# A change to a kernel

A Trainium2 kernel in raw Bass. Each change is traced through the code before it is run; then its result is given, and at the end why.

## The inputs

From the reference program:

~~~python
D_MODEL = 1024
BATCH = 1
SEQ = 512
DEPTH = 1
DEC_BATCH = 8
DEC_SEQ = 16
PAST_LEN = 256
CHUNK = 64
WINDOW = 128
N_BACK = WINDOW // CHUNK
ATTN_WIDTH = D_MODEL // 2
HEAD_DIM = 64
N_HEADS = ATTN_WIDTH // HEAD_DIM
N_KV_HEADS = 2
Q_PER_KV = N_HEADS // N_KV_HEADS
KV_WIDTH = N_KV_HEADS * HEAD_DIM
SSM_WIDTH = D_MODEL - ATTN_WIDTH
SSM_GROUP = 16
SSM_GROUPS = SSM_WIDTH // SSM_GROUP
SSM_STATE = 64
PROJ_WIDTH = ATTN_WIDTH + 2 * KV_WIDTH + SSM_WIDTH
N_EXPERT_GROUPS = 4
EXPERTS_PER_GROUP = 8
N_EXPERTS = N_EXPERT_GROUPS * EXPERTS_PER_GROUP
TOP_K = 2
D_EXPERT = D_MODEL // 2
EPS = 1e-6
NEG = -1e30
kernel_name = 'hymba_swa_sink_s5_hmoe_stream_step'
~~~

The reference program's inputs, by name, type and shape:

~~~text
x_prompt: float32 [1, 512, 1024]
x_sample: float32 [8, 16, 1024]
cache_k: float32 [1, 8, 128, 2, 64]
cache_v: float32 [1, 8, 128, 2, 64]
state_ssm_re: float32 [1, 8, 32, 64]
state_ssm_im: float32 [1, 8, 32, 64]
g_norm_mix: float32 [1, 1024]
w_in: float32 [1, 1024, 1280]
attn_sinks: float32 [1, 8]
ssm_a_re: float32 [1, 32, 64]
ssm_a_im: float32 [1, 32, 64]
ssm_log_dt: float32 [1, 32]
ssm_b_re: float32 [1, 32, 64, 16]
ssm_b_im: float32 [1, 32, 64, 16]
ssm_c_re: float32 [1, 32, 16, 64]
ssm_c_im: float32 [1, 32, 16, 64]
ssm_d: float32 [1, 512]
w_glu: float32 [1, 512, 512]
b_glu: float32 [1, 512]
g_attn_out: float32 [1, 512]
g_ssm_out: float32 [1, 512]
w_out: float32 [1, 1024, 1024]
g_norm_ffn: float32 [1, 1024]
w_router_group: float32 [1, 1024, 4]
b_router_group: float32 [1, 4]
w_router_expert: float32 [1, 1024, 32]
b_router_expert: float32 [1, 32]
w_exp_gate: float32 [1, 32, 1024, 512]
w_exp_up: float32 [1, 32, 1024, 512]
w_exp_down: float32 [1, 32, 512, 1024]
g_final: float32 [1024]
~~~

## The kernel

This version passes the check below. Parts that the changes do not touch are left out, as marked.

~~~python
from contextlib import ExitStack
import numpy as np
import concourse.bass as bass
from concourse import mybir
F32 = mybir.dt.float32
BF16 = mybir.dt.bfloat16
I32 = mybir.dt.int32
U32 = mybir.dt.uint32
ALU = mybir.AluOpType
ACT = mybir.ActivationFunctionType
AX = mybir.AxisListType
P = 128
D = 1024
SEQ = 512
NB, LS = 8, 16
TOK = SEQ + NB * LS
NT = TOK // P
KD = D // P
HD = 64
NKV, QPK = 2, 4
WIN = 128
NK = WIN + LS
G, GC, NS = 32, 16, 64
R = G // 2
T = 8
NC = TOK // T
NCP = SEQ // T
W = 512
GB = W // P
# ... lines 30 to 32 left out
TT = 64
KH = DE // P
# ... lines 35 to 41 stand in the diff
MAGIC = 1.5 * 2.0 ** 23
TWO_PI = (6.28125, 0.0019350051879882812, 3.019916050561733e-07)
def build(nc, a, o):
    with ExitStack() as ctx:
# ... lines 46 to 49 left out
        slot = [sb(f"slot{i}", [P, 12288]) for i in range(2)]
# ... lines 51 to 54 left out
        sum_w = slot[0][:, 0:4096].rearrange("p (r i m) -> p r i m", r=R, i=2)
        conv_w = slot[0][:, 4096:8192].rearrange("p (g m) -> p g m", g=G)
        out_tab = slot[0][:, 8192:12288].rearrange("p (r i t c) -> p r i t c", r=R, i=2, t=T)
        bp = conv_w.rearrange("p (r i) (s c) -> p r i s c", i=2, s=T)
        tab_tmp = [slot[0][:, 8192 + 2048 * i:10240 + 2048 * i] for i in range(2)]
        u_stage = slot[0][:, 0:2560].rearrange("p (b s n) -> p b s n", b=GB, s=T)
        rot_tmp = [slot[0][:, 1024 * i:1024 * i + 1024].rearrange("p (r n) -> p r n", r=R)
                   for i in range(3)]
        w_u = slot[1][:, 0:4096].rearrange("p (k n) -> p k n", k=KD)
        w_qkv = slot[1][:, 4096:10240].rearrange("p (k n) -> p k n", k=KD)
# ... lines 65 to 70 stand in the diff
        decay = slot[0][:, 3072:4096].rearrange("p (r n) -> p r n", r=R)
        x_t = reg_h.rearrange("p (k t) -> p k t", k=KD)
        spare = slot[0][:, 2560:3584]
        states = reg_h[:, 0:2560].rearrange("p (r i n) -> p r i n", r=R, i=2)
        mix_sq = reg_h[:, 0:2560].rearrange("p (b t) -> p b t", b=GB)
        dec_tmp = reg_h[:, 4608:5120].rearrange("p (i r b) -> p i r b", i=4, r=R)
        skip_tmp = reg_h[0:GC, 4608:5120].rearrange("p (g c) -> p g c", g=G)
        y_t = reg_h[:, 2560:5120].rearrange("p (b t) -> p b t", b=GB)
        mix_t = y_t
        roll = [reg_h[:, 2560 + 1024 * i:3584 + 1024 * i].rearrange("p (r n) -> p r n", r=R) for i in range(2)]
        x_sq = reg_x.rearrange("p (k t) -> p k t", k=KD)
        u_c = reg_x[:, 0:2560].rearrange("p (g n) -> p g n", g=G)
        y_g = reg_x[:, 0:2560].rearrange("p (b t) -> p b t", b=GB)
        attn_t = reg_x[:, 2560:5120].rearrange("p (h t) -> p h t", h=QPK)
        q_t = reg_f[:, 0:2560].rearrange("p (h t) -> p h t", h=QPK)
        kd_t = reg_f[:, 2560:3712].rearrange("p (b n) -> p b n", b=NB)
        v_old = reg_f[:, 3712:4736].rearrange("p (b n) -> p b n", b=NB)
        resid = reg_f.rearrange("p (i n) -> p i n", i=NT)
        k_t = sb("k_t", [P, TOK])
        kv_row = sb("kv_row", [P, NT, 256])
        sums = sb("sums", [P, 2, R, NC])
        sums_f = sums[:].rearrange("p i r n -> p (i r n)")
        v_t = sums_f[:, 1920:2560]
        v_new = sums[0:LS, 0].rearrange("p r n -> p (r n)")[:, 0:NB * P].rearrange("p (b n) -> p b n", b=NB)
        kv_f = kv_row[:].rearrange("p i n -> p (i n)")
        rstd_row = sb("rstd_row", [P, TOK])
        probs = sb("probs", [P, 2, 1024])
# ... lines 98 to 103 stand in the diff
        a_re, a_im = tables[:, 0:R], tables[:, R:2 * R]
        ssm_b, ssm_c = [tables[:, 2 * R + 2 * R * GC * n:2 * R + 2 * R * GC * (n + 1)]
                        .rearrange("p (i r c) -> p i r c", i=2, r=R) for n in range(2)]
        av_sqr = tables[:, 2 * R:2 * R + 512]
        h0 = tables[:, 2 * R + 4 * R * GC:TABLES].rearrange("p (i r b) -> p i r b", i=2, r=R)
        bbar = sb("bbar", [P, 2, R, GC])
        bbar_f = bbar[:].rearrange("p i r c -> p (i r c)")
        pw = sb("pw", [P, 2, T, R])
        prep = sb("prep", [P, 32, R])
        h_last = sb("h_last", [P, 2, R])
        h_dec = sb("h_dec", [P, 2, R, NB])
# ... lines 115 to 117 left out
        before = sb("before", [P, P])
# ... lines 119 to 125 left out
        skip = sb("skip", [GC, G])
# ... lines 127 to 130 left out
        stat = sb("stat", [P, 8, NT])
# ... lines 132 to 134 left out
        both, place, le_m = [kv_f[:, 640 + 160 * n:800 + 160 * n].rearrange("p (i e) -> p i e", i=NT)
                             for n in range(3)]
# ... lines 137 to 165 left out
        gate_m = [slot[0][:, 0:4096], slot[1][:, 0:4096], band[:, 4096:8192], band[:, 0:4096]]
        up_m = [slot[0][:, 4096:8192], slot[1][:, 4096:8192], band[:, 8192:12288]]
        down_m = [slot[0][:, 8192:12288], slot[1][:, 8192:12288], band[:, 12288:16384]]
        gate_w, up_w = [halves(x) for x in gate_m], [halves(x) for x in up_m]
        down_w = [[x[:, D * k:D * k + D] for k in range(KH)] for x in down_m]
        pp = [ctx.enter_context(nc.psum_tensor(f"pair{i}", [P, 2, 512], F32)) for i in range(4)]
# ... lines 172 to 182 left out
        got = [slot[0][:, 2048 * i:2048 * i + 2048].rearrange("p (k n) -> p k n", k=2) for i in range(NT)]
        fin = [slot[1][:, 1024 * i:1024 * i + 1024] for i in range(NT)]
        u_scr = nc.dram_tensor("u_scr", [W, T, NC], F32).ap()
        y_scr = nc.dram_tensor("y_scr", [W, T, NC], F32).ap()
# ... lines 187 to 189 left out
        names = """
            in_cols in_tables in_small in_x0 in_x1 in_x2 in_x3 in_w_u in_w_k in_w_qkv in_w_att in_attn in_resid in_rows
            out_w
            y_kept y_shift decay_used streams_ready hf_kept idx_ps idx_ready y_moved row_in gu_half sg_half h_half ht_half htc_half hid_seen row_asked
# ... lines 194 to 208 stand in the diff
        got_in = [s[f"got{i}"] for i in range(NT)]
        def logits(i):
            return pp[3][:, 1, 256:256 + NR] if i == 2 else pp[3][:, 0, NR * i:NR * i + NR]
        block = ctx.enter_context(nc.Block())
        def tiles_of(eng, e):
            first = eng.value_load(first_i[0:1, bass.ds(e, 1)], min_val=0, max_val=TILES_MAX - 1)
            end = eng.value_load(first_i[0:1, bass.ds(e + 1, 1)], min_val=1, max_val=TILES_MAX)
            return first, end
        gate_v, up_v, down_v = a["w_exp_gate"], a["w_exp_up"], a["w_exp_down"]
        @block.sync
        def _(sp):
# ... lines 220 to 229 left out
            sp.dma_start(v_old, a["cache_v"].rearrange("b k n -> k b n")).then_inc(s["in_attn"], 16)
            sp.wait_ge(s["proj_ps"], 6)
            sp.dma_start(w_att, a["w_out"][:, 0:GB]).then_inc(s["in_w_att"], 16)
            for b in range(GB):
                sp.wait_ge(s["u_out"], b + 1)
                sp.dma_start(u_scr[b * P:(b + 1) * P], u_stage[:, b]).then_inc(s["u_stored"], 16)
            sp.wait_ge(s["u_stored"], 16 * GB)
            sp.wait_ge(s["rstd_ps"], 1)
            us = u_scr.rearrange("(g c) s n -> s c g n", c=GC)
            for t in range(T):
                sp.dma_start(u_c[GC * t:GC * t + GC], us[t]).then_inc(s["u_in"], 16)
            sp.wait_ge(s["kv_out"], 3)
            for n, name in enumerate(("k", "v")):
                sp.dma_start(o[f"new_{name}_prompt"], kv_row[:, NT - 2, P * n:P * n + P])\
                    .then_inc(s["cache_out"], 16)
                for b in range(NB):
                    sp.dma_start(o[f"new_{name}_sample"][b, WIN - LS:WIN, :],
                                 kv_row[LS * b:LS * b + LS, NT - 1, P * n:P * n + P]).then_inc(s["cache_out"], 16)
                sp.dma_start(o[f"new_{name}_sample"][:, 0:WIN - LS, :], a[f"cache_{name}"][:, LS:WIN, :])\
# ... lines 249 to 251 left out
            for t in range(T):
                sp.dma_start(conv_w[GC * t:GC * t + GC, :, GC * t:P], kern[0:GC, :, 0:P - GC * t])\
                    .then_inc(s["conv_in"], 16)
            rows_of = lambda x: x.rearrange("(i p) n -> p i n", p=P)
            sp.wait_ge(s["sc_ps"], 16)
            sp.wait_ge(s["streams_ready"], 1)
            sp.dma_start(resid[:, 0:2], rows_of(a["x_rows"])[:, 0:2]).then_inc(s["in_resid"], 16)
            sp.wait_ge(s["conv_in"], 16 * T)
            sp.dma_start(w_ssm, a["w_out"][:, GB:KD]).then_inc(s["out_w"], 16)
            sp.wait_ge(s["states_done"], 3)
# ... lines 262 to 273 stand in the diff
                sp.dma_start(gate_m[g], gate_v[e]).then_inc(gate_in[g], 16)
            def load_up(q, e):
                sp.dma_start(up_m[q], up_v[e]).then_inc(up_in[q], 16)
# ... lines 277 to 283 stand in the diff
            sp.wait_ge(s["av_ps"], NT)
            sp.dma_start(resid[:, 2:NT], rows_of(a["x_rows"])[:, 2:NT]).then_inc(s["in_resid"], 16)
            sp.dma_start(w_r, a["w_router"].rearrange("(p k) n -> p k n", k=KD)).then_inc(s["in_rows"], 16)
# ... lines 287 to 292 stand in the diff
            load_up(1, 1)
            for i in range(NT - 1):
                sp.wait_ge(s["op_out"], NT + i + 1)
                sp.dma_start(rows_of(resid_scr)[:, i], resid[:, i, :]).then_inc(s["resid_kept"], 16)
                sp.wait_ge(s["ffn_done"], i + 1)
                sp.dma_start(hf_rows[i], hf[i]).then_inc(s["hf_kept"], 16)
            sp.wait_ge(s["op_ps"], 2 * NT)
            load_gate(1, 1)
            load_gate(2, 2)
            sp.wait_ge(s["op_out"], 2 * NT)
            sp.dma_start(rows_of(resid_scr)[:, NT - 1], resid[:, NT - 1, :]).then_inc(s["resid_kept"], 16)
# ... lines 304 to 312 left out
            load_gate(3, 3)
            sp.wait_ge(s["pos_done"], 1)
            def load_expert(n, e, more):
# ... lines 316 to 318 left out
                if more:
                    load_gate((n + 1) % 4, e + 1)
# ... lines 321 to 330 left out
            sp.dma_start(resid, rows_of(resid_scr)).then_inc(s["resid_back"], 16)
# ... lines 332 to 340 left out
            sp.wait_ge(s["cache_out"], 16 * 2 * (NB + 2))
        @block.gpsimd
        def _(pool):
# ... lines 344 to 386 left out
            pool.sem_inc(s["pow_ready"], 1)
# ... lines 388 to 415 left out
            for n in range(1, GB):
                pool.wait_ge(s["mixsq_done"], n + 1)
# ... lines 418 to 436 left out
            with pool.Fori(0, NE) as e:
                first, end = tiles_of(pool, e)
                pool.wait_ge(s["base_step"], e + first + 1)
# ... lines 440 to 487 left out
        def _(pe):
# ... lines 489 to 518 left out
            def chunk_sums(h):
# ... lines 520 to 522 left out
                for j in range(4):
                    r = 4 * q + j
                    for m in range(2):
                        ins = pe.matmul(pp[2][HD * m:HD * m + HD, i, NC * j:NC * j + NC],
                                        sum_w[:, r, i, HD * m:HD * m + HD], u_c[:, 2 * r + m, :],
                                        start=True, stop=True)
                ins.then_inc(s["sum_ps"], 1)
            def kernels(q):
                if q >= 1:
                    pe.wait_ge(s["kern_out"], 2 * q)
                for j in range(4):
                    r = 4 * q + j
                    for table, out in ((ssm_c, slice(P * j, P * j + GC)), (None, slice(P * j + GC, P * j + P))):
                        for i in range(2):
                            for m in range(2):
                                rows = slice(HD * m, HD * m + HD)
                                right = out_tab[rows, r, i, 0:T - 1, :] if table is None else table[rows, i, r, :]
                                ins = pe.matmul(pp[2][0:GC, m, out], bbar[rows, i, r, :], right,
                                                start=i == 0, stop=i == 1)
# ... lines 542 to 552 stand in the diff
                        for m in range(2):
                            rows = slice(HD * m, HD * m + HD)
                            ins = pe.matmul(out[m], out_tab[rows, r, i].rearrange("p t c -> p (t c)"),
# ... lines 556 to 561 stand in the diff
                    ins = pe.transpose(pp[3][:, n // 4, P * (n % 4):P * (n % 4) + P], x[:, P * i:P * i + P], ident[:])
                ins.then_inc(s["kv_ps"], 1)
            def scores(n):
# ... lines 565 to 571 left out
                for h in range(2):
                    for v in range(NKV):
                        rows = slice(HD * v, HD * v + HD)
                        ins = pe.matmul(sc[:, 2 * v + h, lo:256], q_t[rows, 2 * hp + h, P * m:P * m + P],
                                        k_t[rows, P * (m - 1) + lo:P * (m + 1)], start=True, stop=True)
                        if h == 1:
                            ins.then_inc(s["sc_ps"], 1)
            def turn_probs(n):
# ... lines 580 to 582 left out
                if n >= 1:
                    pe.wait_ge(s["pt_out"], n)
                pr = soft[n % 3].rearrange("p (h n) -> p h n", h=QPK)
                for kt in range(0 if m else 1, 2):
                    for h in range(QPK):
                        ins = pe.transpose(pp[1][:, kt, P * h:P * h + P], pr[:, h, P * kt:P * kt + P], ident[:])
                ins.then_inc(s["pt_ps"], 1)
            def weighted(m):
                pe.wait_ge(s["pt_out"], 2 * m + 2)
                if m >= 1:
                    pe.wait_ge(s["attn_done"], m)
                first = 0 if m else 1
                for kt in range(first, 2):
                    for v in range(NKV):
                        ins = pe.matmul(pp[3][HD * v:HD * v + HD, 0, :],
                                        kv_row[:, m - 1 + kt, P + HD * v:P + HD * v + HD],
                                        turned[kt][:, 512 * v:512 * v + 512], start=kt == first, stop=kt == 1)
                ins.then_inc(s["av_ps"], 1)
            def squares(m):
                pe.wait_ge(s["av_sq"], m + 1)
                if m == NT - 1:
                    pe.wait_ge(s["rs_done"], 1)
                sq = rstd_row if m == NT - 1 else av_sqr
                for h in range(QPK):
# ... lines 607 to 624 stand in the diff
            pe.matmul(pp[2][:, 0, :], ones[:], x_sq[:, 0, 0:SEQ], start=True, stop=True)
            pe.matmul(pp[2][:, 1, 0:P], ones[:], x_sq[:, 0, SEQ:TOK], start=True, stop=True).then_inc(s["rstd_ps"], 1)
# ... lines 627 to 633 left out
            for n in range(8):
                if n < 3:
                    project(7 + n)
                elif n == 3:
                    for q in range(4):
                        turn_bp(q)
                elif n == 4:
                    pe.wait_ge(s["bp_out"], 8)
                    pe.wait_ge(s["u_in"], 16 * T)
                    for h in range(8):
                        chunk_sums(h)
                elif n < 7:
# ... lines 646 to 661 left out
            pe.wait_ge(s["attn_done"], 2)
            pe.wait_ge(s["sc_read"], 8)
            pe.wait_ge(s["pt_out"], 8)
            for t in range(2):
                for n in range(2):
                    out_project(t, n)
            pe.wait_ge(s["conv_in"], 16 * T)
            pe.wait_ge(s["kern_out"], 8)
            pe.wait_ge(s["states_done"], 3)
            for q in range(4):
# ... lines 672 to 713 stand in the diff
            for n in range(GB):
                if n == 1:
                    squares(NT - 1)
                if n >= 2:
                    pe.wait_ge(s["sig_done"], n - 1)
                for k in range(GB):
                    if n == 0:
                        pe.wait_ge(s["gelu_done"], k + 1)
                    pe.matmul(pp[n % 2][:, 0, :], w_glu[:, k, P * n:P * n + P], y_g[:, k, 0:512],
                              start=k == 0, stop=k == GB - 1)
                    ins = pe.matmul(pp[n % 2][:, 1, 0:P], w_glu[:, k, P * n:P * n + P], y_g[:, k, 512:TOK],
                                    start=k == 0, stop=k == GB - 1)
                ins.then_inc(s["glu_ps"], 1)
            def router_turn(i):
                pe.wait_ge(s["op_out"], NT + i + 1)
                if i >= 1:
                    pe.wait_ge(s["xf_out"], i)
                for k in range(KD):
                    ins = pe.transpose(pp[0][:, k // 4, P * (k % 4):P * (k % 4) + P], resid[:, i, k:D:KD],
                                       ident[:])
                ins.then_inc(s["xf_tr"], 1)
            def router(i):
                pe.wait_ge(s["xf_out"], i + 1)
                xf = probs[:, i % 2].rearrange("p (k t) -> p k t", k=KD)
                if i == 0:
                    pe.wait_ge(s["w_r_done"], 1)
                elif i == 3:
                    pe.wait_ge(s["lg_read"], 1)
                to = logits(i)
                for k in range(KD):
# ... lines 744 to 760 stand in the diff
                                        ones[:, 0:1], start=True, stop=True)
                    ins.then_inc(s["ssq_ps"], 1)
# ... lines 763 to 793 left out
            def expert(n, e, rounds):
                g, q, e_n = n % 4, n % 3, n
                gates, loads = rounds * 3 + (n // 4 + 1), rounds * 4 + (n // 3 + 1)
                first, end = tiles_of(pe, e)
# ... lines 798 to 838 left out
            pe.wait_ge(s["diag_done"], 1)
# ... lines 840 to 844 left out
            for n, i in enumerate(by_pe):
# ... lines 846 to 850 left out
                ins.then_inc(s["summed"], 1)
        @block.scalar
        def _(act):
# ... lines 854 to 874 left out
            def bp_copy(h):
                act.wait_ge(s["bp_tr"], h + 1)
                act.copy(sum_w[:, 2 * h:2 * h + 2], pp[2][:, h % 2, :].rearrange("p (r i m) -> p r i m", r=2, i=2))\
                    .then_inc(s["bp_out"], 1)
            def sum_copy(h):
                q, i = h // 2, h % 2
                act.wait_ge(s["sum_ps"], h + 1)
                act.copy(sums[:, i, 4 * q:4 * q + 4, :],
                         pp[2][:, i, 0:4 * NC].rearrange("p (r n) -> p r n", r=4)).then_inc(s["sum_out"], 1)
            kv = kern[0:GC].rearrange("p (r m) n -> p r m n", m=2)
            def kern_copy(h):
                q, m = h // 2, h % 2
                act.wait_ge(s["kern_ps"], h + 1)
                act.copy(kv[:, 4 * q:4 * q + 4, m, :],
                         pp[2][0:GC, m, :].rearrange("p (r n) -> p r n", r=4)).then_inc(s["kern_out"], 1)
            uv = u_c.rearrange("p (r m) n -> p r m n", m=2)
            def ssm_copy(h):
# ... lines 892 to 898 stand in the diff
                for h in range(rows):
                    dst, x = src(h)
# ... lines 901 to 903 left out
            def pt_copy(n):
                act.wait_ge(s["pt_ps"], n + 1)
                if n < 8:
                    for kt in range(0 if n >= 2 else 1, 2):
                        ins = act.copy(turned[kt].rearrange("p (v u n) -> p v u n", v=2, u=2)[:, :, n % 2],
                                       pp[1][:, kt, :].rearrange("p (v n) -> p v n", v=2))
# ... lines 910 to 917 stand in the diff
                return lambda h: (pr[:, h, lo:256], pr[:, h, lo:256])
            def stream(j):
                pr = soft[(8 + j) % 3][:, 0:3 * NK].rearrange("p (b n) -> p b n", b=3)
                sc = pp[0][:, j % 2, 0:3 * NK].rearrange("p (b n) -> p b n", b=3)
                return lambda b: (pr[:, b, :], sc[:, b, :])
            def square_out(m):
                act.wait_ge(s["av_ps"], m + 1)
# ... lines 925 to 927 left out
            def rs_root(n, part):
                act.wait_ge(s["rs_done"], n + 1)
                act.activation(part, part, ACT.Sqrt).then_inc(s["rs_act"], 1)
            exps(0, QPK, unit(0))
            exps(1, QPK, unit(1))
            for n in range(8):
                if n == 3:
                    act.wait_ge(s["u_stored"], 16 * GB)
                    act.wait_ge(s["rot_done"], 1)
                    for h in range(8):
                        bp_copy(h)
                elif n == 4:
                    for h in range(8):
                        sum_copy(h)
                elif 5 <= n < 7:
# ... lines 943 to 948 left out
                    square_out(n // 2)
# ... lines 950 to 970 stand in the diff
            for n in range(GB):
                act.wait_ge(s["glu_ps"], n + 1)
                act.activation(mix_sq[:, n, 0:512], pp[n % 2][:, 0, :], ACT.Sigmoid, bias=b_glu[:, n:n + 1])
                act.activation(mix_sq[:, n, 512:TOK], pp[n % 2][:, 1, 0:P], ACT.Sigmoid, bias=b_glu[:, n:n + 1])\
                    .then_inc(s["sig_done"], 1)
# ... lines 976 to 981 stand in the diff
                act.activation(stat[:, 4, i:i + 1], stat[:, 4, i:i + 1], ACT.Sqrt).then_inc(s["ffn_sqrt"], 1)
            for i in range(NT):
                act.wait_ge(s["op_out"], NT + i + 1)
                act.activation(sums_f[:, 0:D], resid[:, i, :], ACT.Square, accum_out=stat[:, 3, i:i + 1])\
# ... lines 986 to 991 left out
                act.copy(probs[:, i % 2], pp[0][:].rearrange("p b n -> p (b n)")).then_inc(s["xf_out"], 1)
# ... lines 993 to 1003 left out
            with act.Fori(0, NE) as e:
                first, end = tiles_of(act, e)
                with act.Fori(first, end) as w:
# ... lines 1007 to 1011 left out
                    act.copy(hid_t[:, 0:2], htp[0].rearrange("p (k t) -> p k t", k=2)).then_inc(s["htc_half"], 1)
                    act.wait_ge(s["ht_ready"], w + 1)
                    act.copy(hid_t[:, 2:4], htp[1].rearrange("p (k t) -> p k t", k=2)).then_inc(s["ht_copied"], 1)
                    act.wait_ge(s["y_ready"], w + 1)
                    act.wait_ge(s["y_kept"], 16 * w + 48)
                    act.copy(y_out, yp).then_inc(s["y_copied"], 1)
            for i in range(NT):
                if i in by_pe:
                    act.wait_ge(s["summed"], i // 2 + 1)
                else:
                    act.wait_ge(s["fin_sq"], i // 2 + 1)
                act.activation(fin[i], by_pe[i] if i in by_pe else resid[:, i, :], ACT.Square, accum_out=stat[:, 5, i:i + 1])\
                    .then_inc(s["fin_ss"], 1)
                act.wait_ge(s["fin_ms"], i + 1)
                act.activation(stat[:, 6, i:i + 1], stat[:, 6, i:i + 1], ACT.Sqrt).then_inc(s["fin_sqrt"], 1)
        @block.vector
        def _(dve):
# ... lines 1029 to 1033 left out
            tt, ts, stt = dve.tensor_tensor, dve.tensor_scalar, dve.scalar_tensor_tensor
# ... lines 1035 to 1061 left out
            ins.then_inc(s["sq_sum"], 1)
# ... lines 1063 to 1078 left out
            def proj_out(n):
                dve.wait_ge(s["proj_ps"], n + 1)
                t = pp[n % 2] if n < 6 else pp[2]
                if n >= 6:
# ... lines 1083 to 1085 left out
                    tt(out[:, NCP:NC, :], t[:, 1, 0:P].rearrange("p (n s) -> p n s", s=T),
                       rstd_row[:, SEQ:TOK].rearrange("p (n s) -> p n s", s=T), ALU.mult).then_inc(s["u_out"], 1)
# ... lines 1088 to 1134 left out
            def step_table(i):
                t1, t2 = [x[:, 0:R * (T - 1) * GC].rearrange("p (r s c) -> p r s c", r=R, s=T - 1) for x in tab_tmp]
                pr, pi = [pw[:, n, 1:T, :].rearrange("p s r -> p r s").unsqueeze(3).to_broadcast([P, R, T - 1, GC])
# ... lines 1138 to 1148 left out
            def rotations(first, end):
                re, im = rot
                if first == 0:
                    step(dve.memset(re[:, :, 0:1], 1.0))
                    step(dve.memset(im[:, :, 0:1], 0.0))
                    dve.wait_ge(s["pow_ready"], 1)
# ... lines 1155 to 1220 left out
            def before_exp(n, rows, src, sink):
# ... lines 1222 to 1230 left out
                ts(neg, m, -1.0, None, ALU.mult).then_inc(s["neg_done"], 1)
# ... lines 1232 to 1239 left out
            def masked(n):
                m, hp = n // 2, n % 2
                lo = 0 if m else P
                pr = soft[n % 3].rearrange("p (h n) -> p h n", h=QPK)[:, :, lo:256]
                sc = pp[0][:].rearrange("p b (h n) -> p (b h) n", h=2)[:, :, lo:256]
                dve.wait_ge(s["sc_ps"], 2 * n + 2)
                if n >= 3:
                    dve.wait_ge(s["pt_ps"], n - 2)
                tt(pr, sc, mask[:, lo:256].unsqueeze(1).to_broadcast([P, QPK, 256 - lo]), ALU.add)\
                    .then_inc(s["sc_read"], 1)
                dve.wait_ge(s["sc_read"], n + 1)
                before_exp(n, QPK, pr, sink_row[:].rearrange("p (v u h) -> p v u h", v=2, u=2)[:, :, hp])
            def unit_out(n):
                lo = 0 if n >= 2 else P
                pr = soft[n % 3].rearrange("p (h n) -> p h n", h=QPK)
                after_exp(n, QPK, lambda h: pr[:, h, lo:256])
            def attn_out(m):
# ... lines 1257 to 1262 left out
                else:
                    for h in range(QPK):
                        ins = ts(attn_t[:, h, SEQ:TOK].rearrange("p (b t) -> p b t", b=NB),
                           src.rearrange("p (b h t) -> p b h t", b=NB, h=QPK)[:, :, h, :],
                           g_attn[:, h:h + 1], None, ALU.mult)
                ins.then_inc(s["attn_done"], 1)
            def group_norm(n, part, sums_of):
                dve.wait_ge(s["ssq_ps"], (NT - 1, NT, NT + 1)[n])
                ts(part, sums_of, 1.0 / W, EPS, ALU.mult, ALU.add).then_inc(s["rs_done"], 1)
                dve.wait_ge(s["rs_act"], n + 1)
# ... lines 1273 to 1280 stand in the diff
            kv_rows()
            proj_out(6)
            masked(1)
            rotations(0, 4)
            for n in range(8):
# ... lines 1286 to 1292 left out
                if n == 1:
                    rotations(4, 6)
                    dve.sem_inc(s["rot_done"], 1)
                elif n in (3, 4):
# ... lines 1297 to 1299 left out
                elif n == 6:
# ... lines 1301 to 1303 left out
            group_norm(0, stat[:, 1, 0:NT - 1], pp[3][:, 1, 0:NT - 1])
            dve.wait_ge(s["in_resid"], 16)
            op_out(0)
            op_out(1)
            def stream_in(j):
                nb = min(3, NB - 3 * j)
                n = 8 + j
                dve.wait_ge(s["sc_ps"], n + 9)
                sc = pp[0][:, j % 2, 0:nb * NK].rearrange("p (b n) -> p b n", b=nb)
                dve.wait_ge(s["pt_ps"], n - 2)
                before_exp(n, nb, sc, None)
            def stream_out(j):
                pr = soft[(8 + j) % 3][:, 0:3 * NK].rearrange("p (b n) -> p b n", b=3)
                after_exp(8 + j, min(3, NB - 3 * j), lambda b: pr[:, b, :])
            stream_in(0)
            stream_in(1)
            stream_out(0)
            stream_in(2)
# ... lines 1322 to 1328 stand in the diff
            for n in range(GB):
                dve.wait_ge(s["sig_done"], n + 1)
                tt(mix_t[:, n, :].rearrange("p (n t) -> p t n", t=T), y_g[:, n, :].rearrange("p (t n) -> p t n", t=T),
# ... lines 1332 to 1337 stand in the diff
                ts(stat[:, 4, i:i + 1], stat[:, 3, i:i + 1], 1.0 / D, EPS, ALU.mult, ALU.add).then_inc(s["ffn_ms"], 1)
                dve.wait_ge(s["ffn_sqrt"], i + 1)
                step(dve.reciprocal(stat[:, 4, i:i + 1], stat[:, 4, i:i + 1]))
                if i == NT - 1:
# ... lines 1342 to 1348 stand in the diff
            def route(lo, hi):
                r, n = slice(lo, hi), hi - lo
                bc = lambda x, m: x.unsqueeze(2).to_broadcast([P, n, m])
                dve.wait_ge(s["lg_ps"], hi)
                for i in range(lo, hi):
                    ins = stt(logit[:, i], logits(i), stat[:, 4, i:i + 1], b_r[:], ALU.mult, ALU.add)
                ins.then_inc(s["lg_read"], 1)
                dve.wait_ge(s["lg_read"], {0: 1, 2: 2, 3: 3}[lo])
# ... lines 1357 to 1382 left out
                step(stt(chosen, rt[:, 0, r].unsqueeze(1).to_broadcast([P, 2, n]), float(EPG), chosen,
# ... lines 1384 to 1389 left out
                for i in range(lo, hi):
                    ins = tt(tiles_before[:, i + 1], tiles_before[:, i], both[:, i], ALU.add)
                    if i < NT - 1:
# ... lines 1393 to 1403 stand in the diff
                        route(2, 3)
                    ffn_norm(i)
# ... lines 1406 to 1410 left out
            step(stt(place, pl, 1.0, both, ALU.add, ALU.mult))
            step(ts(place_e[:, :, 0].rearrange("p e i -> p i e"), place, -1.0, None, ALU.add))
            step(dve.tensor_copy(place_e[:, :, 1].rearrange("p e i -> p i e"), pair[:, 1]))
            def selection(place_of):
                tt(sel, iota_t[:].unsqueeze(1).to_broadcast([P, NT, P]),
                   place_of[:, 0].unsqueeze(2).to_broadcast([P, NT, P]), ALU.is_equal)
                stt(tok_id[:, :, 2], place_of[:, 1], 2.0, tok_4[:], ALU.mult, ALU.add).then_inc(s["sel_ready"], 1)
# ... lines 1418 to 1455 left out
            with dve.Fori(0, NE) as e:
                first, end = tiles_of(dve, e)
# ... lines 1458 to 1474 left out
            def mean_square(i):
                dve.wait_ge(s["fin_ss"], i + 1)
                ts(stat[:, 6, i:i + 1], stat[:, 5, i:i + 1], 1.0 / D, EPS, ALU.mult, ALU.add).then_inc(s["fin_ms"], 1)
# ... lines 1478 to 1485 left out
            ins.then_inc(s["diag_done"], 1)
# ... lines 1487 to 1563 left out
~~~

## The check

Each version is built for the chip and then run in the instruction-level simulator with its race detector on. The run must end, and the outputs must be finite and agree with the reference within bounds. A version can fail by a data race, a semaphore race, a deadlock, NaN or inf, wrong values, a read of memory that it has not written, or a refusal by the build. The simulator fills memory that was never written with NaN and refuses most reads of bytes that still belong to an earlier tile. The race detector takes semaphore waits and drains, with what follows from them, as order. Queue order serves between TensorE's matmuls and transposes, except in the row-tile case below; on another engine it does not order a compute instruction's write after an earlier compute instruction's read, whatever the distance. It also counts as data races, when nothing orders them, two engines on one PSUM bank and 32-partition quadrant, reads included; two matmuls from different row tiles of one tiling mode into one bank and quadrant; and two Pool instructions in which different Q7 cores both read or both write the same 16 partitions, the cores being counted from each operand's start partition. A wait on an engine's compute instruction covers its earlier compute instructions. Most reads of SBUF or PSUM bytes last written under another tensor's name are refused, padding included.

## Change 1, to the kernel above

~~~diff
--- before.py
+++ after.py
@@ -35,7 +35,8 @@
 TILES_MAX = 2 * TOK // TT + NE
 EPS = 1e-6
 SCALE = HD ** -0.5
-OP_PAIR = (0, 1, 2, 0, 2, 1, 2, 1, 2, 1)
+OP_PAIR = (0, 1, 1, 2, 2, 1, 2, 1, 2, 1)
+TILE2_AT = (3, 4, 6, 8, 10, 12, 13, 15)
 TABLES = 2 * R + 4 * R * GC + 2 * R * NB
 MASKED = -1e30
 NO_ROW = 4096.0
@@ -65,6 +66,7 @@
         w_att = slot[1][:, 4096:8192].rearrange("p (k n) -> p k n", k=GB)
         w_ssm = slot[1][:, 0:4096].rearrange("p (k n) -> p k n", k=GB)
         w_glu = slot[1][:, 8192:10240].rearrange("p (k n) -> p k n", k=GB)
+        held = slot[0][:, 0:1024]
         rot = [slot[1][:, 8192 + 1024 * i:9216 + 1024 * i].rearrange("p (r n) -> p r n", r=R)
                for i in range(2)]
         kern = slot[1][:, 0:4096].rearrange("p (g m) -> p g m", g=G)
@@ -98,6 +100,7 @@
         soft = [probs[:, 0], probs[:, 1], slot[1][:, 10240:11264]]
         probs_t = band[:, 15360:16384]
         turned = [probs_t, slot[1][:, 11264:12288]]
+        late = [turned[0], turned[1], turned[0]]
         bp_buf = sb("bp_buf", [P, 1024])
         q_z = bp_buf[:].rearrange("p (b v h t) -> p b v h t", b=NB, v=NKV, h=QPK)
         tables = sb("tables", [P, TABLES])
@@ -194,15 +197,16 @@
             const_done dve_step pool_step sq_done rstd_ps rstd_act rstd_done xg_done proj_ps proj_out
             kv_ps kv_out u_out u_stored u_in prep_act prep_dve bbar_done bp_ready bp_tr bp_out
             out_tab_done kern_ps kern_out conv_zero kern_done conv_in sum_ps sum_out states_done y_ps
-            y_out_done y_stored y_in gelu_done glu_ps sig_done mix_done mixsq_done sc_ps neg_done
+            y_out_done gelu_done glu_ps sig_done mix_done mixsq_done sc_ps neg_done
             exp_done norm_done pt_ps pt_out av_ps av_sq attn_done attn_z vnew_in states_out cache_out
             ssq_ps rs_act rs_done op_ps op_out ffn_sq ffn_done xf_tr xf_out lg_ps lg_out route_act
             pair_done place_ps pos_done mixsum_done weighed resid_kept resid_back down_part sel_ready
             xt_ready xt_copied gu_ready sg_ready h_ready ht_ready ht_copied y_ready
             y_copied fin_out fin_sq fin_ms fin_sqrt fin_done sc_read base_step place_ready rows_done
-            pow_ready ffn_ms ffn_sqrt fin_ss diag_done summed sq_sum rot_done w_r_done lg_read""".split()
+            pow_ready ffn_ms ffn_sqrt fin_ss diag_done summed sq_sum rot_done w_r_done lg_read held_done""".split()
         names += [f"{n}_in{q}" for n, held in (("gate", 4), ("up", 3), ("down", 3)) for q in range(held)]
         names += [f"got{i}" for i in range(NT)]
+        names += [f"y_stored{q}" for q in range(4)] + [f"y_in{q}" for q in range(4)]
         s = {n: sem(n) for n in names}
         gate_in, up_in, down_in = [[s[f"{n}_in{q}"] for q in range(held)]
                                    for n, held in (("gate", 4), ("up", 3), ("down", 3))]
@@ -262,12 +266,19 @@
             sp.dma_start(w_glu, a["w_glu"].rearrange("(k p) n -> p k n", p=P)).then_inc(s["out_w"], 16)
             for b in range(NB):
                 sp.dma_start(v_new[:, b, :], kv_row[LS * b:LS * b + LS, NT - 1, P:256]).then_inc(s["vnew_in"], 16)
-            sp.wait_ge(s["y_out_done"], 8)
             ys = y_scr.rearrange("(g c) t n -> t c g n", c=GC)
-            for t in range(T):
-                sp.dma_start(ys[t], u_c[GC * t:GC * t + GC]).then_inc(s["y_stored"], 16)
-            sp.wait_ge(s["y_stored"], 16 * T)
-            sp.dma_start(y_t, y_scr.rearrange("(b p) t n -> p b (t n)", p=P)).then_inc(s["y_in"], 16)
+            y_rows_of = y_scr.rearrange("(b p) t n -> p b (t n)", p=P)
+            def y_back(q):
+                sp.wait_ge(s[f"y_stored{q}"], 16 * T)
+                sp.dma_start(y_t[:, q], y_rows_of[:, q]).then_inc(s[f"y_in{q}"], 16)
+            for q in range(4):
+                sp.wait_ge(s["y_out_done"], 2 * q + 2)
+                for t in range(T):
+                    sp.dma_start(ys[t][:, 8 * q:8 * q + 8], u_c[GC * t:GC * t + GC, 8 * q:8 * q + 8])\
+                        .then_inc(s[f"y_stored{q}"], 16)
+                if q >= 1:
+                    y_back(q - 1)
+            y_back(3)
             sp.dma_start(o["state_prompt"], h_last[:]).then_inc(s["states_out"], 16)
             sp.dma_start(o["state_sample"], h_dec[:]).then_inc(s["states_out"], 16)
             def load_gate(g, e):
@@ -277,7 +288,6 @@
             def load_down(q, e):
                 sp.dma_start(down_m[q], down_v[e]).then_inc(down_in[q], 16)
             sp.wait_ge(s["y_ps"], 8)
-            load_gate(0, 0)
             load_up(0, 0)
             load_down(0, 0)
             hf_rows = hf_scr.rearrange("(i p h) n -> i p (h n)", p=P, h=2)
@@ -287,6 +297,8 @@
             sp.dma_start(gf[:], a["g_norm_ffn"].rearrange("o (p k) -> (o p) k", k=KD)).then_inc(s["in_rows"], 16)
             sp.dma_start(g_ffn[:], a["g_norm_ffn"].to_broadcast((P, D))).then_inc(s["in_rows"], 16)
             sp.dma_start(g_fin[:], a["g_final"].to_broadcast((P, D))).then_inc(s["in_rows"], 16)
+            sp.wait_ge(s["op_out"], 4)
+            load_gate(0, 0)
             sp.wait_ge(s["glu_ps"], GB)
             sp.dma_start(down_m[1][:, 0:2048], down_v[1][:, 0:2048]).then_inc(s["down_part"], 16)
             sp.wait_ge(s["op_ps"], NT)
@@ -542,11 +554,13 @@
                                 if j == 3 and table is None and i == 1:
                                     ins.then_inc(s["kern_ps"], 1)
             def ssm_out(q):
-                if q >= 1:
-                    pe.wait_ge(s["y_out_done"], 2 * q)
+                if q == 1:
+                    pe.wait_ge(s["op_out"], 1)
+                elif q >= 2:
+                    pe.wait_ge(s["y_out_done"], 2 * (q - 1))
                 for j in range(4):
                     r = 4 * q + j
-                    out = [pp[2][:, m, NC * j:NC * j + NC] for m in range(2)]
+                    out = [pp[2 - 2 * (q % 2)][:, m, NC * j:NC * j + NC] for m in range(2)]
                     for m in range(2):
                         pe.matmul(out[m], conv_w[:, 2 * r + m, :], u_c[:, 2 * r + m, :], start=True, stop=False)
                     for i in range(2):
@@ -556,6 +570,9 @@
                                             states[rows, r, i, :], start=False, stop=i == 1)
                             if j == 3 and i == 1:
                                 ins.then_inc(s["y_ps"], 1)
+                    if r in TILE2_AT:
+                        d = TILE2_AT.index(r)
+                        out_step(2, d // 4, d % 4)
             def turn_kv():
                 pe.wait_ge(s["proj_out"], 6)
                 for n, (x, i) in enumerate([(v_t, i) for i in range(NT)] + [(k_t, NT - 2), (k_t, NT - 1)]):
@@ -607,18 +624,28 @@
                     ins = pe.matmul(pp[3][:, 1, m:m + 1], sq[:, P * h:P * h + P], ones[:, 0:1],
                                     start=h == 0, stop=h == QPK - 1)
                 ins.then_inc(s["ssq_ps"], 1)
-            def out_project(t, n):
+            def out_step(t, n, k):
                 i, m = t % NT, t // NT
                 left = (attn_t, mix_t)[m]
-                if n == 0 and t >= 2:
-                    earlier = [u + 1 for u in range(t) if OP_PAIR[u] == OP_PAIR[t]]
-                    if earlier:
-                        pe.wait_ge(s["op_out"], earlier[-1])
+                if n == 0 and k == 0:
+                    if t == 2:
+                        pe.wait_ge(s["op_out"], 2)
+                        pe.wait_ge(s["attn_done"], 3)
+                    elif t == 3:
+                        pe.wait_ge(s["y_out_done"], 6)
+                        pe.wait_ge(s["attn_done"], 4)
+                    elif t == 4:
+                        pe.wait_ge(s["op_out"], 4)
+                        pe.wait_ge(s["attn_done"], NT)
+                    elif t >= 6:
+                        pe.wait_ge(s["op_out"], t - 1)
+                ins = pe.matmul(pp[OP_PAIR[t]][:, n, :], left[:, k, P * i:P * i + P],
+                                (w_att, w_ssm)[m][:, k, 512 * n:512 * n + 512], start=k == 0, stop=k == GB - 1)
+                if n == 1 and k == GB - 1:
+                    ins.then_inc(s["op_ps"], 1)
+            def out_project(t, n):
                 for k in range(GB):
-                    ins = pe.matmul(pp[OP_PAIR[t]][:, n, :], left[:, k, P * i:P * i + P],
-                                    (w_att, w_ssm)[m][:, k, 512 * n:512 * n + 512], start=k == 0, stop=k == GB - 1)
-                if n == 1:
-                    ins.then_inc(s["op_ps"], 1)
+                    out_step(t, n, k)
             pe.wait_ge(s["in_w_k"], 16)
             project(0)
             pe.wait_ge(s["sq_sum"], 1)
@@ -672,42 +699,59 @@
                 ssm_out(q)
             pe.wait_ge(s["streams_ready"], 1)
             pe.wait_ge(s["in_attn"], 32)
-            pe.wait_ge(s["op_out"], 2)
-            for j in range(3):
-                bs = range(3 * j, min(3 * j + 3, NB))
-                if j == 2:
+            def sample_scores(j):
+                if j == 0:
                     pe.wait_ge(s["y_out_done"], 8)
-                    out_project(2, 0)
+                elif j == 2:
                     pe.wait_ge(s["exp_done"], 9)
-                for b in bs:
+                for b in range(3 * j, min(3 * j + 3, NB)):
                     ins = pe.matmul(pp[0][:, j % 2, NK * (b - 3 * j):NK * (b - 3 * j) + NK],
                                     q_z[:, b].rearrange("p v h t -> p (v h t)"), kd_t[:, b, :], start=True, stop=True)
                 ins.then_inc(s["sc_ps"], 1)
-            for j in range(3):
-                bs = range(3 * j, min(3 * j + 3, NB))
+            def sample_turn(j):
                 n = 8 + j
+                if j == 0:
+                    pe.wait_ge(s["held_done"], 1)
                 pe.wait_ge(s["norm_done"], n + 1)
                 pe.wait_ge(s["pt_out"], n)
-                pr = soft[(8 + j) % 3][:, 0:3 * NK].rearrange("p (b n) -> p b n", b=3)
-                for b in bs:
+                pr = soft[n % 3][:, 0:3 * NK].rearrange("p (b n) -> p b n", b=3)
+                for b in range(3 * j, min(3 * j + 3, NB)):
                     c = P * (b - 3 * j)
                     pe.transpose(pp[1][:, 0, c:c + P], pr[:, b - 3 * j, 0:WIN], ident[:])
                     ins = pe.transpose(pp[1][0:LS, 1, c:c + P], pr[:, b - 3 * j, WIN:NK], ident[:])
                 ins.then_inc(s["pt_ps"], 1)
-                if j == 1:
-                    out_project(2, 1)
-                pe.wait_ge(s["pt_out"], n + 1)
+            def sample_weighted(j):
+                pe.wait_ge(s["pt_out"], 9 + j)
                 if j == 0:
                     pe.wait_ge(s["attn_done"], NT - 1)
                     pe.wait_ge(s["vnew_in"], 16 * NB)
-                for b in bs:
+                for b in range(3 * j, min(3 * j + 3, NB)):
                     for v in range(NKV):
                         c = P * (b - 3 * j) + HD * v
                         t = pp[3][HD * v:HD * v + HD, 0, HD * b:HD * b + HD]
-                        pe.matmul(t, v_old[:, b, HD * v:HD * v + HD], probs_t[:, c:c + HD], start=True, stop=False)
-                        ins = pe.matmul(t, v_new[:, b, HD * v:HD * v + HD], probs_t[0:LS, 512 + c:512 + c + HD],
+                        pe.matmul(t, v_old[:, b, HD * v:HD * v + HD], late[j][:, c:c + HD], start=True, stop=False)
+                        ins = pe.matmul(t, v_new[:, b, HD * v:HD * v + HD], late[j][0:LS, 512 + c:512 + c + HD],
                                         start=False, stop=True)
-            ins.then_inc(s["av_ps"], 1)
+                if j == 2:
+                    ins.then_inc(s["av_ps"], 1)
+            def tile_3(first, end):
+                for d in range(first, end):
+                    out_step(3, d // 4, d % 4)
+            tile_3(0, 1)
+            sample_scores(0)
+            sample_scores(1)
+            tile_3(1, 4)
+            sample_scores(2)
+            tile_3(4, 5)
+            sample_turn(0)
+            tile_3(5, 6)
+            sample_turn(1)
+            sample_weighted(0)
+            tile_3(6, 7)
+            sample_turn(2)
+            sample_weighted(1)
+            tile_3(7, 8)
+            sample_weighted(2)
             pe.wait_ge(s["out_w"], 32)
             pe.wait_ge(s["exp_done"], 11)
             pe.wait_ge(s["pt_out"], 11)
@@ -744,17 +788,15 @@
                     ins = pe.matmul(to, xf[:, k, :], w_r[:, k, :],
                                     start=k == 0, stop=k == KD - 1)
                 ins.then_inc(s["lg_ps"], 1)
-            for t in range(3, 2 * NT):
+            for t in range(4, 2 * NT):
                 i = t - NT
-                if t == 3:
-                    pe.wait_ge(s["sig_done"], GB - 1)
                 if i == 0:
                     pe.wait_ge(s["weighed"], GB)
                 out_project(t, 0)
                 if i >= 2:
                     router(i - 2)
                 out_project(t, 1)
-                if t == 3:
+                if t == 4:
                     pe.wait_ge(s["mixsum_done"], 1)
                     for j in range(NT):
                         ins = pe.matmul(pp[3][:, 1, NT + j:NT + j + 1], mix_sq[:, 0, P * j:P * j + P],
@@ -892,7 +934,8 @@
                 q, m = h // 2, h % 2
                 act.wait_ge(s["y_ps"], h + 1)
                 act.copy(uv[:, 4 * q:4 * q + 4, m, :],
-                         pp[2][:, m, 0:4 * NC].rearrange("p (r n) -> p r n", r=4)).then_inc(s["y_out_done"], 1)
+                         pp[2 - 2 * (q % 2)][:, m, 0:4 * NC].rearrange("p (r n) -> p r n", r=4))\
+                    .then_inc(s["y_out_done"], 1)
             def exps(n, rows, src):
                 act.wait_ge(s["neg_done"], n + 1)
                 act.activation(sm[:, n % 3, 4, 0:rows], sm[:, n % 3, 4, 0:rows], ACT.Exp)
@@ -910,8 +953,8 @@
                     ins.then_inc(s["pt_out"], 1)
                 else:
                     w = P * min(3, NB - 3 * (n - 8))
-                    act.copy(probs_t[:, 0:w], pp[1][:, 0, 0:w])
-                    act.copy(probs_t[0:LS, 512:512 + w], pp[1][0:LS, 1, 0:w]).then_inc(s["pt_out"], 1)
+                    act.copy(late[n - 8][:, 0:w], pp[1][:, 0, 0:w])
+                    act.copy(late[n - 8][0:LS, 512:512 + w], pp[1][0:LS, 1, 0:w]).then_inc(s["pt_out"], 1)
             def unit(n):
                 lo = 0 if n >= 2 else P
                 pr = soft[n % 3].rearrange("p (h n) -> p h n", h=QPK)
@@ -950,21 +993,22 @@
             rs_root(0, stat[:, 1, 0:NT - 1])
             for h in range(8):
                 ssm_copy(h)
+            act.wait_ge(s["op_ps"], 3)
+            act.copy(held, pp[1][:].rearrange("p b n -> p (b n)")).then_inc(s["held_done"], 1)
             for j in range(3):
                 exps(8 + j, min(3, NB - 3 * j), stream(j))
                 if j == 1:
                     pt_copy(8)
             pt_copy(9)
             pt_copy(10)
-            act.wait_ge(s["y_in"], 16)
             for b in range(GB):
+                act.wait_ge(s[f"y_in{b}"], 16)
                 act.activation(y_g[:, b], y_t[:, b], ACT.Gelu_apprx_tanh).then_inc(s["gelu_done"], 1)
             act.wait_ge(s["av_ps"], NT)
             act.wait_ge(s["ssq_ps"], NT - 1)
             act.activation(rstd_row[:, 0:512].rearrange("p (h b t) -> p b h t", h=QPK, b=NB),
                            pp[3][:, 0, :].rearrange("p (b h t) -> p b h t", b=NB, h=QPK), ACT.Square)\
                 .then_inc(s["av_sq"], 1)
-            rs_root(1, stat[:, 1, NT - 1:NT])
             def mix_square(n):
                 act.wait_ge(s["mix_done"], n + 1)
                 act.activation(mix_sq[:, n, :], mix_t[:, n, :], ACT.Square).then_inc(s["mixsq_done"], 1)
@@ -976,6 +1020,7 @@
                 if n >= 1:
                     mix_square(n - 1)
             mix_square(GB - 1)
+            rs_root(1, stat[:, 1, NT - 1:NT])
             rs_root(2, stat[:, 2, :])
             def ffn_root(i):
                 act.wait_ge(s["ffn_ms"], i + 1)
@@ -1273,8 +1318,11 @@
                 step(dve.reciprocal(part, part))
             def op_out(t):
                 i, m = t % NT, t // NT
-                dve.wait_ge(s["op_ps"], t + 1)
-                stt(resid[:, i, :], pp[OP_PAIR[t]][:].rearrange("p b n -> p (b n)"), stat[:, 1 + m, i:i + 1],
+                if t == 2:
+                    dve.wait_ge(s["held_done"], 1)
+                else:
+                    dve.wait_ge(s["op_ps"], t + 1)
+                stt(resid[:, i, :], held if t == 2 else pp[OP_PAIR[t]][:].rearrange("p b n -> p (b n)"), stat[:, 1 + m, i:i + 1],
                     resid[:, i, :], ALU.mult, ALU.add).then_inc(s["op_out"], 1)
             dve.wait_ge(s["in_small"], 48)
             masked(0)
@@ -1322,7 +1370,6 @@
             stream_out(1)
             stream_out(2)
             attn_out(NT - 1)
-            group_norm(1, stat[:, 1, NT - 1:NT], pp[3][:, 1, NT - 1:NT])
             def weigh(n):
                 dve.wait_ge(s["mixsq_done"], n + 1)
                 ts(mix_t[:, n, :], mix_t[:, n, :], g_ssm[:, n:n + 1], None, ALU.mult).then_inc(s["weighed"], 1)
@@ -1332,6 +1379,10 @@
                    mix_sq[:, n, :].rearrange("p (t n) -> p t n", t=T), ALU.mult).then_inc(s["mix_done"], 1)
                 if n >= 1:
                     weigh(n - 1)
+                if n == 1:
+                    dve.wait_ge(s["in_resid"], 32)
+                if n in (1, 2):
+                    op_out(n + 1)
             weigh(GB - 1)
             def ffn_norm(i):
                 dve.wait_ge(s["ffn_sq"], i + 1)
@@ -1342,7 +1393,6 @@
                     dve.wait_ge(s["hf_kept"], 16 * (NT - 1))
                 stt(hf[i], resid[:, i, :], stat[:, 4, i:i + 1], g_ffn[:], ALU.mult, ALU.mult)\
                     .then_inc(s["ffn_done"], 1)
-            dve.wait_ge(s["in_resid"], 32)
             dve.wait_ge(s["in_rows"], 64)
             tt(w_r, w_r, gf[:].unsqueeze(2).to_broadcast([P, KD, NR]), ALU.mult).then_inc(s["w_r_done"], 1)
             dve.memset(tiles_before[:, 0], 0.0)
@@ -1393,11 +1443,12 @@
                         step(ins)
                 if hi == NT:
                     ins.then_inc(s["pair_done"], 1)
-            for t in range(2, 2 * NT):
+            group_norm(1, stat[:, 1, NT - 1:NT], pp[3][:, 1, NT - 1:NT])
+            for t in range(4, 2 * NT):
                 i, m = t % NT, t // NT
-                if t == 3:
+                op_out(t)
+                if t == 4:
                     group_norm(2, stat[:, 2, :], pp[3][:, 1, NT:2 * NT])
-                op_out(t)
                 if m == 1:
                     dve.wait_ge(s["op_out"], t + 1)
                     if i == NT - 1:
~~~

### Trace

1. The hunks in order.
   - Constants: `OP_PAIR` becomes (0,1,1,2,2,1,2,1,2,1), and `TILE2_AT` holds eight steps.
   - `held` = slot[0] columns 0:1024; `late` = turned[0], turned[1], turned[0].
   - Semaphores: `held_done`, `y_stored0..3` and `y_in0..3` replace the single y pair.
   - SP: y goes out and back in four blocks; `load_gate(0, 0)` moves behind `op_out` 4.
   - PE: `ssm_out` alternates pp[2] and pp[0] and carries tile 2 (pp[1]). `out_step` has new waits. The sample attention is split and carries tile 3 (pp[2]). The last loop starts at t = 4, with the mix sums at t == 4.
   - ACT: `ssm_copy` alternates pairs; there is a copy to `held`; `late` is the target of pt_copy 8..10; gelu waits per block; `rs_root(1)` moves after the mix squares.
   - DVE: `op_out(2)` reads `held`; op_out(2) and op_out(3) move into the mix loop; `group_norm(1, ...)` moves to just before the last loop.

2. ssm_out pairs. q=0 uses pp[2] after `kern_out` 8. q=1 uses pp[0] after `op_out` 1, and `sc_read` 8 was awaited before. q=2 uses pp[2] after `y_out_done` 2, and q=3 uses pp[0] after `y_out_done` 4. ACT reads `pp[2 - 2 * (q % 2)]`, which matches. Closed.

3. Does tile 2 interleave safely? r=3,4,6,8,10,12,13,15 gives d=0..7, so n=0 k=0..3 and then n=1 k=0..3. The first step waits `op_out` 2, so tile 1 has left pp[1], and `attn_done` 3. The ssm groups are in other banks, so no `first_mm` clears tile 2's bits. `op_ps` reaches 3 after the ssm matmuls of r=15. Closed.

4. Is slot[0] 0:1024 free for `held`? ACT writes it after ssm_copy(7), so after `y_ps` 8, the gate under which the old gate DMA overwrote 0:4096. The reader is op_out(2) after `held_done`. The new gate DMA waits `op_out` 4, which follows that read. `sample_turn(0)` waits `held_done` 1 before reusing pp[1]. Closed.

5. y blocks. For q, groups 8q..8q+7 are r=4q..4q+3, complete at `y_out_done` 2q+2. They are channels 128q..128q+127, exactly `y_rows_of[:, q]`. Eight stores give 128 = 16*T on `y_stored{q}`, awaited before the load. Gelu(b) overwrites reg_x columns 640b..640b+639, the same eight groups of u_c, whose stores ended before `y_in{b}`. Block 0 now lands in reg_h 2560:3200 (`roll`) before `y_ps` 8, but SP has passed `states_done` 3. The state code that last uses `roll` is left out, so whether a use follows that count cannot be settled here.

6. `late`. pt_copy(8) writes turned[0], pt_copy(9) turned[1], pt_copy(10) turned[0] again. Can pt_copy(10) overrun the reads of `sample_weighted(0)`? It waits `pt_ps` 11, raised by sample_turn(2), which PE issues after sample_weighted(0); matmuls complete in program order. For turned[1], `pt_ps` 10 comes after all prompt `weighted` calls. The later down_m[1] tail load sits in part behind omitted lines, but its printed predecessor is `op_ps` NT, after all sample reads. Closed.

7. Score banks: j=0 waits `y_out_done` 8, so q=3 has left pp[0]; j=2 waits `exp_done` 9 before reusing bank 0. Tile 3 starts in pp[2] after `y_out_done` 6, so q=2 is drained. Tile 4 waits `op_out` 4 for the same pair. Tile 5 takes pp[1] after `weighed` 4, hence after the sigmoid reads. Tile 6 waits `op_out` 5, tile 7 `op_out` 6, tile 9 `op_out` 8. Closed.

8. Is there a cycle? op_out(2) in the mix loop needs `in_resid` 32, which SP issues after `av_ps` 5; PE raises that before the GLU. op_out(3) needs `op_ps` 4, also before the GLU. SP's `op_out` 4 wait comes after its `in_rows` loads. ACT reaches `rs_root(1)` after mix_square(3), which needs `mix_done` 4; DVE supplies it before group_norm(1). Then `rs_done` 2 and `rs_act` 2 meet. No cycle.

9. The moved `group_norm(1, stat[:, 1, NT - 1:NT], pp[3][:, 1, NT - 1:NT])` has DVE read pp[3] bank 1, column 4, all four quadrants. Its data are ready at `ssq_ps` 5. Who writes that bank next? At t == 4 PE runs `pe.wait_ge(s["mixsum_done"], 1)` and then `pe.matmul(pp[3][:, 1, NT + j:NT + j + 1], ...)` for j=0..4: columns 5..9 of the same bank, same quadrants.

10. What orders the DVE read before those writes? PE's gates are followed in turn.
   - `op_out` 4 for tile 4 comes from op_out(3), at n=2 of the mix loop, before weigh(3) and so before group_norm(1).
   - `attn_done` 5 is earlier still.
   - `mixsum_done`: the printed Pool loop waits `mixsq_done` n+1, up to 4, which ACT raises from mix_square(3) once `mix_done` 4 is in.
   - `weighed` 4 is awaited only when i == 0, at t=5, after the mix sums, and weigh(3) itself precedes the group_norm read.

   None of these is raised at or after the read.

11. In the other direction, group_norm(1) waits only `ssq_ps` 5, raised by squares(4), well before the mix sums. After `mixsq_done` 4, DVE still does weigh(3), the w_r multiply with its `in_rows` wait, and a memset, while Pool adds and PE runs tile 4. The two sides are concurrent with no wait between them. Before the change the read stood ahead of the mix loop, so `mix_done`, `mixsq_done` and `mixsum_done` carried it to PE; the move drops that path.

12. Do distinct columns save it? No. The Trainium skill's PSUM page says that a TensorE write and a VectorE read in one bank and quadrant collide even on disjoint columns, and it asks for semaphore guards by bank and quadrant. The check counts exactly this.

13. The part of the Pool code between the mixsq waits and `mixsum_done` is left out. To close the gap it would need a wait on a DVE event after group_norm(1), such as `rs_done` 2. Nothing printed suggests one, and the old order needed none. Values would probably be right on many timings, since columns 4 and 5..9 differ; the fault is the missing order.

14. `group_norm(2)` waits `ssq_ps` 6 and comes after op_out(4), so its own read is ordered behind the sums. The five sums finish before the later logits writes in that bank 0. No second fault there.

15. Weighed up: the slot reuse, pair rotation, y blocks and waits all close. The one open item, `roll` under block 0, is only possible. The unordered DVE read and PE write of pp[3] bank 1 follow from printed lines and need no particular schedule for a detector based on waits. The forecast is a data race report on that PSUM bank, between group_norm(1) and the mix-sum matmuls at t == 4.

Verdict before the run: it fails with a data race (chance of passing: 10 in 100).

### Result

The version failed with a data race.

~~~text
PsumBankConflict: PSUM bank conflict (core 0): PE WRITE(pair3) and the earlier DVE READ(pair3) both use PSUM bank 7, partitions 0-31, and nothing orders them: the earlier instruction is DVE instruction #369 and engine PE is only synchronized with DVE instructions through #364.
Prior Instruction I-5374 : DVE TensorScalarPtr wait:S[ssq_ps]>=5 out=[dt.float32@stat_set+9:[[40, 128], [1, 1]]] in=[dt.float32@pair3_set+516:[[1024, 128], [1, 1]], 0.001953125, 0.000001] op0=AluOpType.mult reverse0=False op1=AluOpType.add reverse1=False apply_transpose=False is_tensor_scalar_addr=False is_scalar_tensor_tensor=False is_tensor_tensor_scan=False negate_second_output=False  update:S[rs_done]++1
Current Instruction I-1823 :  PE Matmult wait:S[mixsum_done]>=1 out=[dt.float32@pair3_set+517:[[1024, 128], [1, 1]]] in=[dt.float32@ones_set:[[128, 128], [1, 1]], dt.float32@band_set+5120:[[16384, 128], [1, 128]]] start_tensor_calc=True stop_tensor_calc=True tile_size=(128, 128) tile_position=(0, 0) 
~~~

## Trying a fix

Steps 9 to 11 found it: the read at `pair3` column 516 is `group_norm(1)`, DVE #369, and the write at column 517 is the first mix sum, which waits only `mixsum_done` 1. PE knows DVE through #364. PE must await `rs_done` 2, raised by that read.

~~~diff
--- before.py
+++ after.py
@@ -799,4 +799,5 @@
                 if t == 4:
                     pe.wait_ge(s["mixsum_done"], 1)
+                    pe.wait_ge(s["rs_done"], 2)
                     for j in range(NT):
                         ins = pe.matmul(pp[3][:, 1, NT + j:NT + j + 1], mix_sq[:, 0, P * j:P * j + P],
~~~

The reading instruction itself raises `rs_done` to 2, so all five sums follow it. It needs `ssq_ps` 5, raised before the GLU, and `in_rows` 64, which SP issues before its `op_out` 4 wait; no cycle appears. The third increment needs `ssq_ps` 6, hence follows the new wait, so the count is safe. `group_norm(2)` reads before op_out 6, ahead of the logits in that bank. A later fault hidden behind left-out lines remains the main risk. Chance of passing: 88 in 100.

The patched version passed the check.

The run confirms that `rs_done` 2 supplies the missing order and that no later fault was hidden; the patched version was not run on a chip. The patch cures the fault and keeps the whole change. It gives up an overlap: the mix sums, and PE work behind them, now wait for DVE to get through `weigh(3)`, the `w_r` multiply with its `in_rows` wait and the read. One sentence of the try is false: `ssq_ps` 5 is not raised before the GLU. PE calls `squares(NT - 1)` inside the GLU loop, at n == 1. That is still ahead of the new wait in PE's order, so the argument against a cycle stands.

## Why change 1 failed

The deciding rule comes from the check and the message: two engines on one PSUM bank and quadrant need order between them, and distinct columns do not help.

The fault can reach a chip. If the two accesses overlap there, the Trainium skill's PSUM page gives the error `PSUM_COLLISION`, status 1004 and possibly wrong data in the read.

The trace in hindsight. Steps 9 to 12 decided it, with the right pair, bank and columns.

Step 14 is false in "the later logits writes in that bank 0": `logits(i)` returns `pp[3][:, 1, 256:256 + NR]` for i == 2, so that tile's logits go to bank 1, the bank of the sums. It raises no fault, since `router(2)` runs at t = 9, after the `op_out` 8 wait, and `group_norm(2, ...)` stands between `op_out(4)` and `op_out(5)` on DVE.

Step 5 left `roll` under y block 0 open because of omitted lines; the patched version keeps that code and passed, so the check found no race there. Step 13 rested on unprinted Pool code; the message confirms that no order came from it.

To carry over. When a PSUM access is moved on its engine, list the accesses that other engines make to the same bank and quadrant before and after its new place, reads included and whatever their columns. Confirm that waits, directly or through a chain over other engines, order each of them against the moved access.
